# A change to a kernel

A Trainium2 kernel in raw Bass for eight cores. Each change is traced through the code before it is run; then its result is given, and at the end why.

## The inputs

From the reference program:

~~~python
D_MODEL = 1024
BATCH = 1
SEQ = 1024
DEPTH = 1
FOURIER_GROUPS = 8
FOURIER_GROUP_DIM = 128
FOURIER_WIDTH = FOURIER_GROUPS * FOURIER_GROUP_DIM
ATTN_HEAD_DIM = 64
N_HEADS = D_MODEL // (2 * ATTN_HEAD_DIM)
QK_WIDTH = N_HEADS * 2 * ATTN_HEAD_DIM
V_WIDTH = N_HEADS * 2 * ATTN_HEAD_DIM
IN_WIDTH = FOURIER_WIDTH + 2 * QK_WIDTH + V_WIDTH
N_BRANCHES = 2
D_FF = ((-(-8 * D_MODEL // 3) + 255) // 256) * 256
PLE_DIM = 256
Q_BLOCK = 128
RMS_EPS = 1e-6
kernel_name = "hybrid_fnet_diffattn_encoder_block"
_drawn_inputs = setup_inputs
def setup_inputs(seed: int = 0) -> dict:
    key = jax.random.key(seed)
    ks = jax.random.split(key, 24)
    f32 = jnp.float32
    def w(k, shape, fan_in):
        return jax.random.normal(k, shape, f32) * (fan_in ** -0.5)
    def gain(k, shape):
        return 1.0 + 0.02 * jax.random.normal(k, shape, f32)
    L = DEPTH
    return {
        "x": jax.random.normal(ks[0], (BATCH, SEQ, D_MODEL), f32),
        "p": jax.random.normal(ks[1], (DEPTH, BATCH, SEQ, PLE_DIM), f32),
        "g_mix": gain(ks[2], (L, D_MODEL)),
        "w_in": w(ks[3], (L, D_MODEL, IN_WIDTH), D_MODEL),
        "lambda_q1": 0.1 * jax.random.normal(ks[4], (L, ATTN_HEAD_DIM), f32),
        "lambda_k1": 0.1 * jax.random.normal(ks[5], (L, ATTN_HEAD_DIM), f32),
        "lambda_q2": 0.1 * jax.random.normal(ks[6], (L, ATTN_HEAD_DIM), f32),
        "lambda_k2": 0.1 * jax.random.normal(ks[7], (L, ATTN_HEAD_DIM), f32),
        "g_subln": gain(ks[8], (L, 2 * ATTN_HEAD_DIM)),
        "w_fourier_out": w(ks[9], (L, FOURIER_WIDTH, D_MODEL), FOURIER_WIDTH),
        "w_attn_out": w(ks[10], (L, V_WIDTH, D_MODEL), V_WIDTH),
        "w_branch_gate": w(ks[11], (L, D_MODEL, N_BRANCHES * D_MODEL), D_MODEL),
        "b_branch_gate": 0.02 * jax.random.normal(ks[12], (L, N_BRANCHES * D_MODEL), f32),
        "w_o": w(ks[13], (L, D_MODEL, D_MODEL), D_MODEL),
        "g_ffn": gain(ks[14], (L, D_MODEL)),
        "w_ffn_gate": w(ks[15], (L, D_MODEL, D_FF), D_MODEL),
        "w_ffn_up": w(ks[16], (L, D_MODEL, D_FF), D_MODEL),
        "w_ffn_down": w(ks[17], (L, D_FF, D_MODEL), D_FF),
        "g_ple": gain(ks[18], (L, D_MODEL)),
        "w_ple_gate": w(ks[19], (L, D_MODEL, D_MODEL), D_MODEL),
        "w_ple_proj": w(ks[20], (L, PLE_DIM, D_MODEL), PLE_DIM),
        "g_final": gain(ks[21], (D_MODEL,)),
    }
def setup_inputs(seed=0):
    import zlib
    import numpy as np
    out = dict(_drawn_inputs(seed))
    spreads = {}
    factors = {'g_mix': 3.477,
     'lambda_k1': 4.497,
     'lambda_q2': 4.742,
     'g_subln': 6.993,
     'b_branch_gate': 8.0,
     'g_ffn': 4.655,
     'g_ple': 8.0,
     'g_final': 2.75}
    for name, (base, spread) in spreads.items():
        noise = np.random.default_rng([zlib.crc32(name.encode()), seed]).standard_normal(out[name].shape)
        drawn = base * np.exp(spread * noise) if base else spread * noise
        out[name] = __import__('jax').numpy.asarray(drawn.astype(out[name].dtype))
    for name, factor in factors.items():
        out[name] = (out[name] * factor).astype(out[name].dtype)
    return out
~~~

## The kernel

This version passes the check below. Parts that the changes do not touch are left out, as marked.

~~~python
from contextlib import ExitStack
import concourse.bass as bass
from concourse import mybir
F32 = mybir.dt.float32
F32R = mybir.dt.float32r
ALU = mybir.AluOpType
ACT = mybir.ActivationFunctionType
CORES = 8
P = 128
SEQ = 1024
D = 1024
KT = D // P
TT = SEQ // P
HALF = 512
MIRROR = P // 2
GROUPS = 8
HEADS = 8
HD = 64
PAIRS = HEADS // 2
D_FF = 2816
PLE = 256
EPS = 1e-6
LAMBDA_INIT = 0.8 - 0.6
NJ = -(-D_FF // HALF)
FF_WIDTH = [min(HALF, D_FF - HALF * j) for j in range(NJ)]
CHUNK = 1024
HI_SLOTS = 6
RAW_SLOTS = 10
def column_chunks(name, c0, width=HALF):
    per = CHUNK // width
    return [(name, per * q, per, c0, width) for q in range(KT // per)]
def row_chunks(name, first, count):
    return [(name, r, 1, 0, D) for r in range(first, first + count)]
def parts(kind):
    return 4 if kind in "VAO" else 2
def step_weights(s):
    kind, c = s[:2]
    if kind == "PS":
        return [("x", c, 1, 0, D)]
    if kind == "K":
        return column_chunks("w_in", 2 * D + P * c, P) if s[2] == 0 else []
    if kind == "V":
        return column_chunks("w_in", 3 * D + 2 * P * c, 2 * P) if s[2] == 0 else []
    if kind == "D":
        if c >= NJ - 2:
            first, count = {NJ - 2: (4 * c, 2), NJ - 1: (4 * c - 2, 2 + FF_WIDTH[c] // P)}[c]
            return row_chunks("w_ffn_down", first, count) if s[2] == 0 else []
        chunks = row_chunks("w_ffn_down", 4 * c, FF_WIDTH[c] // P)
    elif kind == "PP":
        chunks = row_chunks("w_ple_proj", 0, PLE // P)
    elif kind in ("FG", "FU"):
        chunks = column_chunks({"FG": "w_ffn_gate", "FU": "w_ffn_up"}[kind], HALF * c, FF_WIDTH[c])
    elif kind in COLUMNS:
        name, c0 = COLUMNS[kind]
        chunks = column_chunks(name, c0 + HALF * c)
    else:
        return []
    n = len(chunks) // parts(kind)
    return chunks[n * s[2]:n * (s[2] + 1)]
COLUMNS = {"Q": ("w_in", D), "U": ("w_in", 0), "G": ("w_branch_gate", 0), "F": ("w_fourier_out", 0),
           "A": ("w_attn_out", 0), "O": ("w_o", 0), "PG": ("w_ple_gate", 0)}
FIRST_KEYS = [("K", c, n) for c in range(2) for n in range(2)]
def schedule():
    def unit(kind, c):
        return [(kind, c, n) for n in range(parts(kind))]
    out = FIRST_KEYS + [("PS", t) for t in range(TT - 1)] + [("RT", 0), ("PS", TT - 1)]
    out += [("V", 0, 0), ("AT", 0), ("AT", 1), ("Q", 0, 0), ("Q", 0, 1), ("Q", 1, 0), ("QT", 0), ("Q", 1, 1)]
    out += [("U", 0, 0), ("QT", 1), ("U", 0, 1), ("V", 0, 1), ("U", 1, 0), ("U", 1, 1), ("UT", 0), ("V", 0, 2), ("UT", 1)]
    out += [("G", 0, 0), ("G", 0, 1), ("V", 0, 3), ("CH", 0)]
    out += unit("G", 1) + unit("F", 0) + [("S", 0)] + unit("F", 1)
    for p in range(PAIRS):
        a, b = 2 * p, 2 * p + 1
        if p == 0:
            out += [("T", a, 0), ("S", b), ("T", a, 1)] + unit("G", 2)
        else:
            out += [("V", p, 0), ("T", a, 0), ("S", b), ("T", a, 1), ("V", p, 1), ("V", p, 2)]
        if p < PAIRS - 1:
            out += [("V", p, 3)] if p else []
            out += [("K", a + 2, 0), ("PV", a), ("T", b, 0), ("OS", a), ("K", a + 2, 1), ("ON", a), ("T", b, 1),
                    ("K", b + 2, 0), ("S", a + 2), ("PV", b), ("OS", b), ("K", b + 2, 1), ("ON", b)]
        else:
            out += [("oT", 0), ("V", p, 3), ("A", 0, 0), ("PV", a), ("T", b, 0), ("OS", a), ("A", 0, 1), ("ON", a),
# ... lines 83 to 91 left out
SCHEDULE = schedule()
STEP = {s: i for i, s in enumerate(SCHEDULE)}
STREAM, USER = [], []
FIRST, COUNT = {}, {}
# ... lines 96 to 99 left out
N_CHUNKS = len(STREAM)
STREAM_AT = {j: n for n, j in enumerate(j for j in range(N_CHUNKS) if STREAM[j][0] != "x")}
MERGES = {("A", 0, 3): 0, ("A", 1, 3): 1}
MAKES_CHUNKS = {_s: _after[0][-1] != "T" and _after[0] not in ("CH", "OS", "ON")
                and _after not in MERGES and _second not in MERGES
                for _s, _after, _second in zip(SCHEDULE, SCHEDULE[1:] + [("end",)], SCHEDULE[2:] + [("end",)] * 2)}
TURN = {}
# ... lines 107 to 111 left out
GATES = {("G", 1, 0): 0, ("F", 0, 0): 1, ("A", 1, 1): 2, ("G", 3, 1): 3}
T_AT = {s: n for n, s in enumerate(s for s in SCHEDULE if s[0] == "T")}
K_AT = {s: n for n, s in enumerate(s for s in TURN if s[0] == "K")}
ST_AT = {s: n for n, s in enumerate(s for s in SCHEDULE if s[0] in ("oT", "mT", "x1T", "pT", "gT", "x2T"))}
ST_BANK = {"oT": (2, 3), "mT": (2, 3), "x1T": (0, 1), "pT": (4,), "gT": (6, 7) * 3, "x2T": (6, 7)}
def used_up():
    done, count = {}, 0
    for s in SCHEDULE:
        if s[0] in ("K", "V", "PS"):
            pass
        elif s[:2] == ("D", NJ - 1):
            count += COUNT[(*s[:2], 0)] if s[2] == 1 else 0
        else:
            count += COUNT[s]
        done[s] = count
    return done
USED = used_up()
def last_step(j):
    s = USER[j]
    if s[0] == "K":
        return (*s[:2], 1)
    if s[0] == "V":
        return (*s[:2], 3)
    if s[:2] == ("D", NJ - 1):
        return (*s[:2], 1)
    return s
def freed_by(j):
    s = USER[j]
    if s[0] == "K":
        return "k_done", 2 * s[1] + 2
    if s[0] == "V":
        return "v_done", 4 * s[1] + 4
    if s[0] == "PS":
        return "a_done", s[1] + 1 if s[1] < TT - 1 else TT + 1
    last = last_step(j)
    return "chunk_done", USED[last] - (FIRST[s] + COUNT[s] - 1 - j)
def homes(pool, chunks):
    free = {at: (-1 if step is None else STEP[step], event) for at, step, event in pool}
    out = {}
    for j in chunks:
        at = min(free, key=lambda a: free[a][0])
        out[j] = (at, *free[at])
        free[at] = (STEP[last_step(j)], freed_by(j))
    return out
LAST_S, LAST_V = ("S", HEADS - 1), ("V", PAIRS - 1, 3)
HI_POOL = [(64 + 4 * r, None, None) for r in range(HI_SLOTS)]
RAW_POOL = [(88 + 4 * r, None, None) for r in range(RAW_SLOTS)]
RAW_POOL += [(at, LAST_S, ("score_done", 2 * HEADS)) for at in (184, 188)]
RAW_POOL += [(at, LAST_V, ("v_done", 4 * PAIRS)) for at in (8, 12, 16, 20)]
HI_HOME = homes(HI_POOL, range(N_CHUNKS))
RAW_HOME = homes(RAW_POOL, [j for j in range(N_CHUNKS) if USER[j][0] != "PS"])
def loads(j):
    return sum(RAW_HOME[i][0] == RAW_HOME[j][0] for i in RAW_HOME if i <= j)
def makes_until(s):
    here = STEP[s]
    n = 0
    while n < N_CHUNKS and HI_HOME[n][1] <= here:
        n += 1
    return n
def needed_until(s):
    ahead = SCHEDULE[STEP[s] + 1:STEP[s] + 2]
    return min(makes_until(s), max([0] + [FIRST[a] + COUNT[a] for a in ahead if COUNT[a]]))
def tiles(ap):
    return ap.rearrange("p (f c) -> p f c", c=P)
def encoder_layer(nc, x, xt, p, stream, g_mix, g_cols, lambda_q1, lambda_k1, lambda_q2, lambda_k2, g_subln,
# ... lines 177 to 179 left out
    with ctx:
        arena_bytes = 212736
        ctx.enter_context(nc.sbuf_tensor("arena", [P, arena_bytes // 4], F32))
        base = 16512
        def place(name, at, shape, dt=F32):
            size = 4
            for n in shape[1:]:
                size *= n
            assert at % 32 == 0 and at + size <= arena_bytes, (name, at, size)
            return nc.alloc_sbuf_tensor_at(name, shape, dt, offset=base + at)
        def sem(name):
            return ctx.enter_context(nc.semaphore(name))
        K = 1024
        h_hi = place("h_hi", 0, [P, TT, KT, P], F32R)
        h_lo = place("h_lo", 32 * K, [P, TT, KT, P], F32R)
        w_hi_buf = {at: place(f"w_hi{at}", at * K, [P, CHUNK], F32R) for at, _, _ in HI_POOL}
        w_raw = {at: place(f"w_raw{at}", at * K, [P, CHUNK]) for at, _, _ in RAW_POOL}
        w_lo_buf = {at: place(f"w_lo{at}", at * K, [P, CHUNK], F32R) for at, _, _ in RAW_POOL}
        xt_tiles = [place(f"xt_tile{k}", (144 + 4 * k) * K, [P, SEQ]) for k in range(KT)]
        x_tiles = [place(f"x_tile{t}", (144 + 4 * t) * K, [P, D]) for t in range(TT)]
        xs_lo = [place(f"xs_lo{t}", (144 + 4 * t) * K, [P, D], F32R) for t in range(TT)]
        x_squares = [place(f"x_squares{r}", (128 + 4 * r) * K, [P, D]) for r in range(4)]
        pos_raw = place("pos_raw", 192 * K, [P, TT, P])
        pos_lo = place("pos_lo", 192 * K, [P, TT, P], F32R)
        pos_hi = place("pos_hi", 196 * K, [P, TT, P], F32R)
        q_nat = place("q_nat", 196 * K, [P, D])
        gain_mix = place("gain_mix", 176 * K, [P, D])
        rstd_row = place("rstd_row", 188 * K, [P, SEQ])
        at_hi = place("at_hi", 160 * K, [P, KT, P], F32R)
        at_lo = place("at_lo", 164 * K, [P, KT, P], F32R)
        a_nat = place("a_nat", 172 * K, [P, D])
        u_nat = place("u_nat", 168 * K, [P, D])
        ut = place("ut", 172 * K, [P, GROUPS, P])
        b1_hi = place("b1_hi", 160 * K, [P, GROUPS, P], F32R)
        b2_hi = place("b2_hi", 164 * K, [P, GROUPS, P], F32R)
        b1 = place("b1", 176 * K, [P, GROUPS, P])
        b1_lo = place("b1_lo", 176 * K, [P, GROUPS, P], F32R)
        b2 = place("b2", 196 * K, [P, GROUPS, P])
        b2_lo = place("b2_lo", 196 * K, [P, GROUPS, P], F32R)
        mixed = place("mixed", 168 * K, [P, GROUPS, MIRROR])
        kept = place("kept", 170 * K, [P, GROUPS, MIRROR])
        chan_raw = place("chan_raw", 192 * K, [P, 2, P])
        chan_lo = place("chan_lo", 192 * K, [P, 2, P], F32R)
        chan_hi = place("chan_hi", 193 * K, [P, 2, P], F32R)
        mask = place("mask", 194 * K, [P, MIRROR])
        ft_hi = place("ft_hi", 168 * K, [P, KT, P], F32R)
        ft_lo = place("ft_lo", 172 * K, [P, KT, P], F32R)
        gate_f = place("gate_f", 200 * K, [P, D])
        gate_a = place("gate_a", 196 * K, [P, D])
        gated_f = place("gated_f", 192 * K, [P, D])
        k_hi = [place(f"k_hi{r}", (128 + 8 * r) * K, [P, SEQ], F32R) for r in range(2)]
        k_lo = [place(f"k_lo{r}", (132 + 8 * r) * K, [P, SEQ], F32R) for r in range(2)]
        k_scaled = [place(f"k_scaled{r}", (132 + 8 * r) * K, [P, SEQ]) for r in range(2)]
        v2 = place("v2", 144 * K, [P, TT, 2, 2 * P], F32R)
        probs = [place(f"probs{c}", (160 + 4 * c) * K, [P, SEQ]) for c in range(2)]
        wt_hi = place("wt_hi", 168 * K, [P, TT, P], F32R)
        wt_lo = place("wt_lo", 172 * K, [P, TT, P], F32R)
        distance = place("distance", 176 * K, [P, SEQ])
        q_hi = place("q_hi", 180 * K, [P, HEADS, P], F32R)
        q_lo = place("q_lo", 184 * K, [P, HEADS, P], F32R)
        o_nat = place("o_nat", 200 * K, [P, D])
        ident = place("ident", 204 * K, [P, P])
        sub_gain = place("sub_gain", 204 * K + 512, [P, P])
        lam_rows = place("lam_rows", 205 * K, [P, 4, HD])
        o_part = place("o_part", 205 * K, [P, P])
        o_sum = place("o_sum", 205 * K + 512, [P, P])
        used = [206 * K]
        def column(name, n):
            used[0] += 32 * (-(-n // 8))
            return place(name, used[0] - 32 * (-(-n // 8)), [P, n])
        x_mean, x_rstd, gain_col = column("x_mean", TT), column("x_rstd", TT), column("gain_col", KT)
        row_max, neg_max, exp_sum = column("row_max", 16), column("neg_max", 16), column("exp_sum", 16)
        inv_sum, coef, o_eps = column("inv_sum", HEADS), column("coef", HEADS), column("o_eps", HEADS)
        o_mean, o_rstd = column("o_mean", HEADS), column("o_rstd", HEADS)
        lam_exp, lam_dot, neg_lam = column("lam_exp", 2), column("lam_dot", 2), column("neg_lam", 1)
        q_scale = column("q_scale", HEADS)
        r_mean, r_rstd = column("r_mean", 4), column("r_rstd", 4)
        r_sum, shifted = column("r_sum", 1), column("shifted", TT + HEADS + 3)
        neg_half, eps_col = column("neg_half", 1), column("eps_col", 1)
        x_own = place("x_own", 128 * K, [P, D])
        gain_ffn = place("gain_ffn", 132 * K, [P, D])
        gain_ple = place("gain_ple", 136 * K, [P, D])
        gain_final = place("gain_final", 140 * K, [P, D])
        p_raw = place("p_raw", 180 * K, [P, PLE])
        pt_hi = place("pt_hi", 181 * K, [P, PLE // P, P], F32R)
        pt_lo = place("pt_lo", 182 * K, [P, PLE // P, P], F32R)
        xg = place("xg", 4 * K, [P, D])
        silu = [place(f"silu{r}", (24 + 2 * r) * K, [P, HALF]) for r in range(2)]
        gu = [place(f"gu{r}", (28 + 2 * r) * K, [P, HALF]) for r in range(2)]
        gt_hi = [place(f"gt_hi{r}", (36 + 2 * r) * K, [P, 4, P], F32R) for r in range(2)]
        gt_lo = [place(f"gt_lo{r}", (40 + 2 * r) * K, [P, 4, P], F32R) for r in range(2)]
        ot_hi = place("ot_hi", 36 * K, [P, KT, P], F32R)
        ot_lo = place("ot_lo", 40 * K, [P, KT, P], F32R)
        mt_hi = place("mt_hi", 24 * K, [P, KT, P], F32R)
        mt_lo = place("mt_lo", 28 * K, [P, KT, P], F32R)
        x1t_hi = place("x1t_hi", 44 * K, [P, KT, P], F32R)
        x1t_lo = place("x1t_lo", 48 * K, [P, KT, P], F32R)
        gated_a = place("gated_a", 52 * K, [P, D])
        merged = place("merged", 56 * K, [P, D])
        x1 = place("x1", 60 * K, [P, D])
        x2 = place("x2", 148 * K, [P, D])
        x2t_hi = place("x2t_hi", 152 * K, [P, KT, P], F32R)
        x2t_lo = place("x2t_lo", 156 * K, [P, KT, P], F32R)
        ple = place("ple", 160 * K, [P, D])
        x3 = place("x3", 164 * K, [P, D])
        junk = place("junk", 168 * K, [P, D])
        x3g = place("x3g", 172 * K, [P, D])
        y = place("y", 176 * K, [P, D])
        banks = ctx.enter_context(nc.psum_tensor("banks", [P, 8, HALF], F32))
        def bank(i, lo=0, hi=HALF):
            return banks[:, i, lo:hi]
        def half(n):
            return slice(n * HALF, (n + 1) * HALF)
        own = (slice(0, HD), slice(HD, P))
        x_in = [sem(f"x_in{t}") for t in range(TT)]
        xt_in = [sem(f"xt_in{k}") for k in range(KT)]
        gain_in, col_in, ident_ld, pos_ld = sem("gain_in"), sem("col_in"), sem("ident_ld"), sem("pos_ld")
        lam_in, q_scale_ld, sub_in = sem("lam_in"), sem("q_scale_ld"), sem("sub_in")
        distance_ld, chan_ld, late_in = sem("distance_ld"), sem("chan_ld"), sem("late_in")
        bias_in = [sem(f"bias_in{n}") for n in range(2)]
        raw_in = {at: sem(f"raw_in{at}") for at in w_raw}
        w_hi, w_lo, chunk_done = sem("w_hi"), sem("w_lo"), sem("chunk_done")
        x_sq, x_inv = sem("x_sq"), sem("x_inv")
        pool_ready, shift_done = sem("pool_ready"), sem("shift_done")
        n_hi, n_lo, rstd_turned, rstd_ready = sem("n_hi"), sem("n_lo"), sem("rstd_turned"), sem("rstd_ready")
        pos_hid, pos_lod = sem("pos_hid"), sem("pos_lod")
        a_done, a_copied = sem("a_done"), sem("a_copied")
        k_done, v_done, turn_read = sem("k_done"), sem("v_done"), sem("turn_read")
        k_scaleds, k_his, k_los, v_his = sem("k_scaleds"), sem("k_his"), sem("k_los"), sem("v_his")
        q_tp, q_his, q_los = sem("q_tp"), sem("q_his"), sem("q_los")
        lam_dots, lam_exped, lam_ready, sub_ready = sem("lam_dots"), sem("lam_exped"), sem("lam_ready"), sem("sub_ready")
        score_done, biased, max_ready, exped = sem("score_done"), sem("biased"), sem("max_ready"), sem("exped")
        inv_done, coef_done, diff_done = sem("inv_done"), sem("coef_done"), sem("diff_done")
        t_done, t_his, t_los = sem("t_done"), sem("t_his"), sem("t_los")
        pv_done, o_parted, o_summed = sem("pv_done"), sem("o_parted"), sem("o_summed")
        o_sq, o_inv, o_done = sem("o_sq"), sem("o_inv"), sem("o_done")
        at_done, at_hid, at_lod = sem("at_done"), sem("at_hid"), sem("at_lod")
        chan_hid, chan_lod, ut_done, ut_copied = sem("chan_hid"), sem("chan_lod"), sem("ut_done"), sem("ut_copied")
        fold_step, b_done, b_hid = sem("fold_step"), sem("b_done"), sem("b_hid")
        b1_lod, b2_lod = sem("b1_lod"), sem("b2_lod")
        ch_done, ft_hid, ft_lod = sem("ch_done"), sem("ft_hid"), sem("ft_lod")
        st_done, st_his, st_los = sem("st_done"), sem("st_his"), sem("st_los")
        sig_done, gated, m_done, xg_done = sem("sig_done"), sem("gated"), sem("m_done"), sem("xg_done")
        x_added, r_sq, r_summed, r_inv = sem("x_added"), sem("r_sq"), sem("r_summed"), sem("r_inv")
        silu_done, gu_done, d_half = sem("silu_done"), sem("gu_done"), sem("d_half")
        ple_sig, ple_mul, x3_done, x3g_done = sem("ple_sig"), sem("ple_mul"), sem("x3_done"), sem("x3g_done")
        y_done = [sem(f"y_done{n}") for n in range(2)]
        out_stored = sem("out_stored")
        block = ctx.enter_context(nc.Block())
        def ge(eng, s, value):
            if value > 0:
                eng.wait_ge(s, value)
        def product_done(s):
            kind, c = s[:2]
            if kind == "K":
                return k_done, 2 * c + s[2] + 1
            if kind == "V":
                return v_done, 4 * c + s[2] + 1
            if s == ("D", NJ - 1, 0):
                return d_half, 1
            return chunk_done, USED[s]
        signal = {"k_done": k_done, "v_done": v_done, "a_done": a_done, "chunk_done": chunk_done,
                  "score_done": score_done}
        def key_bank(s):
            return bank(2 + s[2]) if s[1] == 1 else turn_bank(TURN[s])
        gates = (gate_f, gate_a)
        def turn_of(s):
            return TURN.get(s, TURN.get(s[:2]))
        def turn_bank(turn):
            return bank(6 + turn % 2)
        def pair_tiles(ap):
            return ap.rearrange("p (t e) -> p t e", e=2 * P)
        def st_width(s):
            return {"pT": PLE // P, "gT": FF_WIDTH[s[1]] // P if s[0] == "gT" else 0}.get(s[0], 4)
        def st_dst(s):
            kind, n = s
            part = slice(4 * n, 4 * n + 4)
# ... lines 357 to 364 left out
            if kind == "gT":
                return gt_hi[n % 2][:, 0:st_width(s), :], gt_lo[n % 2][:, 0:st_width(s), :]
            return x2t_hi[:, part, :], x2t_lo[:, part, :]
        def st_bank(s):
            return bank(ST_BANK[s[0]][s[1]], 0, P * st_width(s))
        @block.sync
        def _(sp):
            def load_chunk(j):
                at, _, event = RAW_HOME[j]
                if event:
                    sp.wait_ge(signal[event[0]], event[1])
                sp.dma_start(w_raw[at][:], stream[STREAM_AT[j]]).then_inc(raw_in[at], 16)
            def load_bias(n, gate):
                sp.dma_start(gate[:], b_branch_gate[:, n * D:(n + 1) * D].to_broadcast([P, D])).then_inc(bias_in[n], 16)
            def load_late():
                sp.wait_ge(score_done, 2 * HEADS)
                sp.dma_start(x_own[:], x[0]).then_inc(late_in, 16)
                sp.dma_start(gain_ffn[:], g_ffn.to_broadcast([P, D])).then_inc(late_in, 16)
                sp.dma_start(p_raw[:], p).then_inc(late_in, 16)
                sp.dma_start(gain_ple[:], g_ple.to_broadcast([P, D])).then_inc(late_in, 16)
                sp.dma_start(gain_final[:], g_final.rearrange("(a d) -> a d", a=1).to_broadcast([P, D]))\
                    .then_inc(late_in, 16)
            def load_channels():
                sp.wait_ge(a_done, TT + 1)
                sp.dma_start(chan_raw[:], chan_in).then_inc(chan_ld, 16)
                sp.dma_start(mask[:], mask_in).then_inc(chan_ld, 16)
            def load_distance():
                sp.wait_ge(ch_done, 2)
                sp.dma_start(distance[:], distance_in).then_inc(distance_ld, 16)
                load_bias(1, gate_a)
            sp.dma_start(gain_col[:], g_cols).then_inc(col_in, 16)
            keys0, keys1 = FIRST["K", 0, 0], FIRST["K", 1, 0]
            load_chunk(keys0)
            for k in range(KT):
                sp.dma_start(xt_tiles[k][:], xt[k]).then_inc(xt_in[k], 16)
                if k == 0:
                    load_chunk(keys1)
            sp.dma_start(ident[:], ident_in).then_inc(ident_ld, 16)
            for t in range(TT):
                if t == 4:
                    sp.dma_start(pos_raw[:], pos_in).then_inc(pos_ld, 16)
                sp.wait_ge(n_lo, t + 1)
                sp.dma_start(x_tiles[t][:], x[t]).then_inc(x_in[t], 16)
            early = [(STEP["PS", TT - 1], load_channels), (STEP["CH", 0], load_distance), (STEP[LAST_S], load_late)]
            for n, j in enumerate(sorted(set(RAW_HOME) - {keys0, keys1})):
                while early and RAW_HOME[j][1] >= early[0][0]:
                    early.pop(0)[1]()
                load_chunk(j)
                if n == 2:
                    sp.dma_start(gain_mix[:], g_mix.to_broadcast([P, D])).then_inc(gain_in, 16)
                    sp.dma_start(q_scale[:], q_scale_in).then_inc(q_scale_ld, 16)
                    sp.dma_start(sub_gain[:], g_subln.to_broadcast([P, P])).then_inc(sub_in, 16)
                    for r, lam in enumerate((lambda_q1, lambda_k1, lambda_q2, lambda_k2)):
                        sp.dma_start(lam_rows[:, r, :], lam.to_broadcast([P, HD])).then_inc(lam_in, 16)
                    load_bias(0, gate_f)
            for n in range(2):
                sp.wait_ge(y_done[n], 1)
                sp.dma_start(out[:, half(n)], y[:, half(n)]).then_inc(out_stored, 16)
            sp.wait_ge(out_stored, 32)
        @block.gpsimd
        def _(pool):
            shifts = [0]
            def inverse_rms(rstd, mean, eps, done):
                n = shifts[0] = shifts[0] + 1
                nc.gpsimd.tensor_tensor(shifted[:, n - 1:n], mean, eps, ALU.add).then_inc(shift_done, 1)
                pool.wait_ge(shift_done, n)
                nc.gpsimd.tensor_tensor(rstd, shifted[:, n - 1:n], neg_half[:], ALU.pow).then_inc(done, 1)
            nc.gpsimd.memset(neg_half[:], -0.5).then_inc(pool_ready, 1)
            nc.gpsimd.memset(eps_col[:], EPS).then_inc(pool_ready, 1)
            pool.wait_ge(pool_ready, 2)
            for t in range(TT):
                pool.wait_ge(x_sq, t + 1)
                inverse_rms(x_rstd[:, t:t + 1], x_mean[:, t:t + 1], eps_col[:], x_inv)
            pool.wait_ge(sub_in, 16)
            nc.gpsimd.tensor_scalar(sub_gain[:], sub_gain[:], 1.0 - LAMBDA_INIT, None, ALU.mult)\
                .then_inc(sub_ready, 1)
            for s in SCHEDULE:
                kind, c = s[:2]
                if kind == "OS":
                    pool.wait_ge(o_sq, c + 1)
                    inverse_rms(o_rstd[:, c:c + 1], o_mean[:, c:c + 1], o_eps[:, c:c + 1], o_inv)
                elif s == ("UT", 1):
                    pool.wait_ge(chan_hid, 1)
                    nc.gpsimd.tensor_tensor(chan_lo[:], chan_raw[:], chan_hi[:].bitcast(F32), ALU.subtract)\
                        .then_inc(chan_lod, 1)
                elif s in (("x1T", 1), ("x2T", 1)):
                    n = 0 if kind == "x1T" else 1
                    pool.wait_ge(r_sq, n + 1)
                    inverse_rms(r_rstd[:, n:n + 1], r_mean[:, n:n + 1], eps_col[:], r_inv)
            pool.wait_ge(r_sq, 3)
            nc.gpsimd.tensor_tensor(r_sum[:], r_mean[:, 2:3], eps_col[:], ALU.add).then_inc(r_summed, 1)
            pool.wait_ge(r_summed, 1)
            pool.wait_ge(r_sq, 4)
            inverse_rms(r_rstd[:, 2:3], r_mean[:, 3:4], r_sum[:], r_inv)
        @block.scalar
        def _(act):
            made = [0]
            def chunk_hi(j):
                at, _, event = HI_HOME[j]
                if event:
                    act.wait_ge(signal[event[0]], event[1])
                if USER[j][0] == "PS":
                    t = USER[j][1]
                    act.wait_ge(x_inv, t + 1)
                    nc.scalar.activation(w_hi_buf[at][:], x_tiles[t][:], ACT.Copy, scale=x_rstd[:, t:t + 1])\
                        .then_inc(w_hi, 1)
                else:
                    act.wait_ge(raw_in[RAW_HOME[j][0]], 16 * loads(j))
                    nc.scalar.copy(w_hi_buf[at][:], w_raw[RAW_HOME[j][0]][:]).then_inc(w_hi, 1)
            def his_until(n):
                for j in range(made[0], n):
                    chunk_hi(j)
                made[0] = max(made[0], n)
            def square(src, dst, mean, done, width=D):
                nc.scalar.activation(dst, src, ACT.Square, scale=width ** -0.5, accum_out=mean).then_inc(done, 1)
            def square_x(t):
                act.wait_ge(x_in[t], 16)
                square(x_tiles[t][:], x_squares[t % 4][:], x_mean[:, t:t + 1], x_sq)
            def turned_hi(k):
                act.wait_ge(xt_in[k], 16)
                nc.scalar.activation(h_hi[:, :, k, :], xt_tiles[k][:].rearrange("p (t n) -> p t n", n=P), ACT.Copy,
                                     scale=gain_col[:, k:k + 1]).then_inc(n_hi, 1)
            def keys_hi(s):
                c, part = s[1], half(s[2])
                act.wait_ge(turn_read, TURN[s] + 1)
                nc.scalar.copy(k_hi[c % 2][:, part], k_scaled[c % 2][:, part]).then_inc(k_his, 1)
# ... lines 491 to 589 left out
                    act.wait_ge(r_inv, 2)
                    nc.scalar.activation(ple[:, half(c)], bank(2 + c), ACT.Sigmoid, scale=r_rstd[:, 1:2])\
                        .then_inc(ple_sig, 1)
                his_until(makes_until(s) if MAKES_CHUNKS[s] else needed_until(s))
            for n in range(2):
                act.wait_ge(x3_done, n + 1)
                square(x3[:, half(n)], junk[:, half(n)], r_mean[:, 2 + n:3 + n], r_sq)
            act.wait_ge(r_inv, 3)
            act.wait_ge(x3g_done, 1)
            nc.scalar.activation(y[:, half(0)], x3g[:, half(0)], ACT.Copy, scale=r_rstd[:, 2:3]).then_inc(y_done[0], 1)
        @block.vector
        def _(dve):
            made = [0]
            def lo_part(dst, src, hi):
                return nc.vector.tensor_tensor(dst, src, hi.bitcast(F32), ALU.subtract)
            def chunk_lo(j):
                hi = w_hi_buf[HI_HOME[j][0]][:]
                dve.wait_ge(w_hi, j + 1)
                if USER[j][0] == "PS":
                    t = USER[j][1]
                    nc.vector.scalar_tensor_tensor(xs_lo[t][:], x_tiles[t][:], x_rstd[:, t:t + 1], hi.bitcast(F32),
                                                   ALU.mult, ALU.subtract).then_inc(w_lo, 1)
                else:
                    at = RAW_HOME[j][0]
                    lo_part(w_lo_buf[at][:], w_raw[at][:], hi).then_inc(w_lo, 1)
            def los_until(n):
                for j in range(made[0], n):
                    chunk_lo(j)
                made[0] = max(made[0], n)
            def turned_lo(k):
                dve.wait_ge(n_hi, k + 1)
                nc.vector.scalar_tensor_tensor(h_lo[:, :, k, :], xt_tiles[k][:].rearrange("p (t n) -> p t n", n=P),
                                               gain_col[:, k:k + 1], h_hi[:, :, k, :].bitcast(F32),
                                               ALU.mult, ALU.subtract).then_inc(n_lo, 1)
            def keys_scaled(s):
                c, part = s[1], half(s[2])
                dve.wait_ge(*product_done(s))
                nc.vector.tensor_tensor(k_scaled[c % 2][:, part], key_bank(s), rstd_row[:, part], ALU.mult)\
                    .then_inc(turn_read, 1)
            def keys_lo(s):
                c, part = s[1], half(s[2])
                dve.wait_ge(k_his, K_AT[s] + 1)
                lo_part(k_lo[c % 2][:, part], k_scaled[c % 2][:, part], k_hi[c % 2][:, part]).then_inc(k_los, 1)
            def queries(c):
                dve.wait_ge(q_scale_ld, 16)
                dve.wait_ge(chunk_done, USED["Q", c, 1])
                nc.vector.scalar_tensor_tensor(
                    tiles(q_nat[:, half(c)]), tiles(turn_bank(TURN["Q", c])), x_rstd[:, 0:1],
                    q_scale[:, 4 * c:4 * c + 4].unsqueeze(2).broadcast_to([P, 4, P]), ALU.mult, ALU.mult)\
                    .then_inc(turn_read, 1)
            def query_los(c):
                dve.wait_ge(q_his, c + 1)
                heads = slice(4 * c, 4 * c + 4)
                lo_part(q_lo[:, heads, :], tiles(bank(4 + c)), q_hi[:, heads, :]).then_inc(q_los, 1)
            los_until(1)
            dve.wait_ge(col_in, 16)
            for k in range(KT):
                turned_lo(k)
                if k == 0:
                    los_until(2)
            dve.wait_ge(pos_hid, 1)
            lo_part(pos_lo[:], pos_raw[:], pos_hi[:]).then_inc(pos_lod, 1)
            los_until(7)
            def diff(h):
                sum0, sum1 = exp_sum[:, 2 * h:2 * h + 1], exp_sum[:, 2 * h + 1:2 * h + 2]
                col = slice(h, h + 1)
                dve.wait_ge(exped, 2 * h + 2)
                nc.vector.reciprocal(inv_sum[:, col], sum1).then_inc(inv_done, 1)
                nc.vector.scalar_tensor_tensor(o_eps[:, col], sum0, EPS, sum0, ALU.mult, ALU.mult)
                dve.wait_ge(inv_done, h + 1)
                nc.vector.scalar_tensor_tensor(coef[:, col], sum0, neg_lam[:], inv_sum[:, col], ALU.mult, ALU.mult)\
                    .then_inc(coef_done, 1)
                dve.wait_ge(coef_done, h + 1)
                nc.vector.scalar_tensor_tensor(probs[0][:], probs[1][:], coef[:, col], probs[0][:],
                                               ALU.mult, ALU.add).then_inc(diff_done, 1)
            def fold():
                cos, sin = ut[:, :, 0:MIRROR], ut[:, :, MIRROR:P]
                m = mask[:].unsqueeze(1).broadcast_to([P, GROUPS, MIRROR])
                nc.vector.tensor_tensor(b2[:, :, MIRROR:P], sin, m, ALU.mult).then_inc(fold_step, 1)
                nc.vector.tensor_tensor(mixed[:], cos, m, ALU.mult).then_inc(fold_step, 1)
                nc.vector.tensor_copy(b1[:, :, 0:MIRROR], cos)
                dve.wait_ge(fold_step, 2)
                nc.vector.tensor_tensor(kept[:], sin, b2[:, :, MIRROR:P], ALU.subtract).then_inc(fold_step, 1)
                dve.wait_ge(fold_step, 3)
                nc.vector.tensor_tensor(b1[:, :, MIRROR:P], mixed[:], kept[:], ALU.add).then_inc(b_done, 1)
                nc.vector.tensor_scalar(b2[:, :, 0:MIRROR], b2[:, :, MIRROR:P], -1.0, None, ALU.mult)\
                    .then_inc(b_done, 1)
            for s in SCHEDULE:
                kind, c = s[:2]
                if kind == "K" and c >= 2:
                    keys_scaled(s)
                elif kind == "RT":
                    dve.wait_ge(rstd_ready, 2)
                    for keys in FIRST_KEYS:
                        keys_scaled(keys)
                elif s == ("PS", TT - 1):
                    for keys in FIRST_KEYS:
                        keys_lo(keys)
                    dve.wait_ge(gain_in, 16)
                    dve.wait_ge(a_done, TT + 1)
                    for n in range(2):
                        nc.vector.tensor_tensor(a_nat[:, half(n)], bank(4 + n), gain_mix[:, half(n)], ALU.mult)\
                            .then_inc(a_copied, 1)
                elif kind == "Q" and s[2] == 1:
                    queries(c)
                elif s == ("G", 0, 0):
                    for n, (src, hi, lo, done) in enumerate(((b1, b1_hi, b1_lo, b1_lod), (b2, b2_hi, b2_lo, b2_lod))):
                        dve.wait_ge(b_hid, n + 1)
                        lo_part(lo[:], src[:], hi[:]).then_inc(done, 1)
# ... lines 699 to 823 left out
            nc.vector.tensor_scalar(y[:, half(1)], x3g[:, half(1)], r_rstd[:, 2:3], None, ALU.mult).then_inc(y_done[1], 1)
        @block.tensor
        def _(pe):
            def passes(out_ap, a_hi, a_lo, b_hi, b_lo, first, last):
                for q, (a, b) in enumerate(((a_hi, b_hi), (a_hi, b_lo), (a_lo, b_hi))):
                    ins = nc.tensor.matmul(out_ap, a, b, start=first and q == 0, stop=last and q == 2)
                return ins
            def chunk(j, width):
                pe.wait_ge(w_hi, j + 1)
                pe.wait_ge(w_lo, j + 1)
                lo = xs_lo[USER[j][1]] if USER[j][0] == "PS" else w_lo_buf[RAW_HOME[j][0]]
                return [b[:].rearrange("p (k n) -> p k n", n=width) for b in (w_hi_buf[HI_HOME[j][0]], lo)]
            def columns(s, out_ap, a_hi, a_lo, width=HALF):
                per = CHUNK // width
                for q in range(COUNT[s]):
                    hi, lo = chunk(FIRST[s] + q, width)
                    for i in range(per):
                        k = per * (COUNT[s] * s[2] + q) + i
                        ins = passes(out_ap, a_hi[:, k, :], a_lo[:, k, :], hi[:, i, :], lo[:, i, :],
                                     k == 0, k == KT - 1)
                    ins.then_inc(chunk_done, 1)
            def transposes(out_bank, src, n, done):
                for f in range(n):
                    ins = nc.tensor.transpose(bank(out_bank, f * P, (f + 1) * P), src[:, f * P:(f + 1) * P], ident[:])
                ins.then_inc(done, 1)
            own_hi, own_lo = h_hi[:, 0, :, :], h_lo[:, 0, :, :]
            def turn_starts(s):
                if s[0] in "KV" or s[2] == 0:
                    ge(pe, turn_read, turn_of(s) - 1)
            def keys(s):
                c, n = s[1:]
                hi, lo = chunk(FIRST["K", c, 0], P)
                toks = slice(4 * n, 4 * n + 4)
                for k in range(KT):
                    ins = passes(tiles(turn_bank(TURN[s])), hi[:, k, :], lo[:, k, :], h_hi[:, toks, k, :],
                                 h_lo[:, toks, k, :], k == 0, k == KT - 1)
                ins.then_inc(k_done, 1)
            def first_keys():
                weights = [[b[:].rearrange("p (k n) -> p k n", n=P) for b in
                            (w_hi_buf[HI_HOME[j][0]], w_lo_buf[RAW_HOME[j][0]])]
                           for j in (FIRST["K", 0, 0], FIRST["K", 1, 0])]
                for k in range(KT):
                    pe.wait_ge(n_hi, k + 1)
                    for part, rows in ((0, h_hi), (1, h_hi), (0, h_lo)):
                        if part == 0 and rows is h_lo:
                            pe.wait_ge(n_lo, k + 1)
                        for s in FIRST_KEYS:
                            c, n = s[1:]
                            if k == 0 and n == 0 and rows is h_hi:
                                pe.wait_ge(w_lo if part else w_hi, FIRST["K", c, 0] + 1)
                            ins = nc.tensor.matmul(tiles(key_bank(s)), weights[c][part][:, k, :],
                                                   rows[:, 4 * n:4 * n + 4, k, :], start=k == 0 and part == 0 and rows is h_hi,
                                                   stop=k == KT - 1 and rows is h_lo)
                            if k == KT - 1 and rows is h_lo:
                                ins.then_inc(k_done, 1)
            def position_sums(t):
                pe.wait_ge(pos_lod, 1)
                hi, lo = chunk(FIRST["PS", t], D)
                for n in range(2):
                    ins = passes(bank(4 + n), pos_hi[:, t, :], pos_lo[:, t, :], hi[:, 0, half(n)], lo[:, 0, half(n)],
                                 t == 0, t == TT - 1)
                    if t == TT - 1 or n == 1:
                        ins.then_inc(a_done, 1)
            def rstd_turns():
                pe.wait_ge(ident_ld, 16)
                pe.wait_ge(x_inv, TT)
                for t in range(TT):
                    ins = nc.tensor.transpose(bank(t // 4, t % 4 * P, (t % 4 + 1) * P),
                                              x_rstd[:, t:t + 1].broadcast_to([P, P]), ident[:])
                    if t % 4 == 3:
                        ins.then_inc(rstd_turned, 1)
            first_keys()
            for s in SCHEDULE:
                kind, c = s[:2]
                if s in FIRST_KEYS:
                    continue
                if turn_of(s) is not None:
                    turn_starts(s)
                if kind == "K":
                    keys(s)
                elif kind == "RT":
                    rstd_turns()
                elif kind == "PS":
                    position_sums(c)
                elif kind == "V":
                    parts = [chunk(FIRST[kind, c, 0] + q, 2 * P) for q in range(2)]
                    for i in range(2):
                        t = 2 * s[2] + i
                        for k in range(KT):
                            hi, lo = parts[k // 4]
                            ins = passes(turn_bank(TURN[s])[:, 2 * P * i:2 * P * (i + 1)], h_hi[:, t, k, :],
                                         h_lo[:, t, k, :], hi[:, k % 4, :], lo[:, k % 4, :], k == 0, k == KT - 1)
                    ins.then_inc(v_done, 1)
                elif kind == "AT":
                    pe.wait_ge(a_copied, c + 1)
                    pe.wait_ge(rstd_ready, 2)
                    transposes(c, a_nat[:, half(c)], 4, at_done)
                elif kind == "U":
                    pe.wait_ge(at_lod, 2)
                    columns(s, turn_bank(TURN["U", c]), at_hi, at_lo)
                elif kind == "Q":
                    columns(s, turn_bank(TURN["Q", c]), own_hi, own_lo)
                elif kind == "QT":
                    pe.wait_ge(turn_read, TURN["Q", c] + 1)
                    pe.wait_ge(a_copied, 2)
                    transposes(4 + c, q_nat[:, half(c)], 4, q_tp)
                elif kind == "UT":
                    pe.wait_ge(turn_read, TURN["U", c] + 1)
                    transposes(2 + c, u_nat[:, half(c)], 4, ut_done)
                elif kind == "G":
                    columns(s, turn_bank(TURN["G", c]), own_hi, own_lo)
                elif kind == "CH":
                    pe.wait_ge(b1_lod, 1)
                    pe.wait_ge(b2_lod, 1)
                    pe.wait_ge(chan_lod, 1)
                    for n in range(2):
                        groups = slice(4 * n, 4 * n + 4)
                        for trig, (hi, lo) in enumerate(((b1_hi, b1_lo), (b2_hi, b2_lo))):
                            ins = passes(tiles(bank(n)), chan_hi[:, trig, :], chan_lo[:, trig, :], hi[:, groups, :],
                                         lo[:, groups, :], trig == 0, trig == 1)
                        ins.then_inc(ch_done, 1)
                elif kind == "F":
                    pe.wait_ge(ft_lod, 2)
                    columns(s, turn_bank(TURN["F", c]), ft_hi, ft_lo)
                elif kind == "S":
                    if c == 0:
# ... lines 950 to 955 left out
                    for n in range(2):
                        for m, (q, part) in enumerate(((q_hi, 0), (q_hi, 1), (q_lo, 0))):
                            for i, rows in enumerate(own):
                                ins = nc.tensor.matmul(bank(2 * i + n), q[rows, c, :], keys_of[part][rows, half(n)],
                                                       start=m == 0, stop=m == 2)
                                if n == 1 and m == 2:
# ... lines 962 to 967 left out
                elif kind == "PV":
# ... lines 969 to 972 left out
                    for k in range(TT):
                        wide = [(tiles(bank(5, 0, 2 * P)), wt_hi[:, k, :], v2[:, k, :, e])]
                        narrow = [(bank(5, 0, P), wt_lo[:, k, :], v2[:, k, 0, e])]
                        for q, (dst, w, v) in enumerate(narrow + wide if k == TT - 1 else wide + narrow):
                            ins = nc.tensor.matmul(dst, w, v, start=k == q == 0, stop=k == TT - 1 and q == 1)
                    ins.then_inc(pv_done, 1)
                elif kind == "A":
# ... lines 980 to 1053 left out
VECTORS = ["g_mix", "lambda_q1", "lambda_k1", "lambda_q2", "lambda_k2", "g_subln", "b_branch_gate",
           "g_ffn", "g_ple", "g_final"]
def core_tokens(c):
    near = [MIRROR * c + i for i in range(MIRROR)]
    return near + [SEQ - k if k else SEQ // 2 for k in near]
def token_order(c):
    mine = core_tokens(c)
    return mine + [t for t in range(SEQ) if t not in set(mine)]
# ... lines 1062 to 1078 left out
def kernel(**inputs):
# ... lines 1080 to 1099 left out
    args = [nc.dram_tensor(n, a.shape, _mybir.dt.from_np(a.dtype), kind="ExternalInput").ap()
            for n, a in maps[0].items()]
    args.append(nc.dram_tensor("out_0_dram", (P, D), _mybir.dt.float32, kind="ExternalOutput").ap())
# ... lines 1103 to 1109 left out
~~~

## The check

Each version is built for the chip and then run in the instruction-level simulator with its race detector on. The run must end, and the outputs must be finite and agree with the reference within bounds. A version can fail by a data race, a semaphore race, a deadlock, NaN or inf, wrong values, a read of memory that it has not written, or a refusal by the build. The simulator fills memory that was never written with NaN and refuses most reads of bytes that still belong to an earlier tile. The race detector takes semaphore waits and drains, with what follows from them, as order. Queue order serves between TensorE's matmuls and transposes, except in the row-tile case below; on another engine it does not order a compute instruction's write after an earlier compute instruction's read, whatever the distance. It also counts as data races, when nothing orders them, two engines on one PSUM bank and 32-partition quadrant, reads included; two matmuls from different row tiles of one tiling mode into one bank and quadrant; and two Pool instructions in which different Q7 cores both read or both write the same 16 partitions, the cores being counted from each operand's start partition. A wait on an engine's compute instruction covers its earlier compute instructions. Most reads of SBUF or PSUM bytes last written under another tensor's name are refused, padding included.

## Change 1, to the kernel above

~~~diff
--- before.py
+++ after.py
@@ -25,6 +25,7 @@
 FF_WIDTH = [min(HALF, D_FF - HALF * j) for j in range(NJ)]
 CHUNK = 1024
 HI_SLOTS = 6
+IDLE_TURNS = 28
 RAW_SLOTS = 10
 def column_chunks(name, c0, width=HALF):
     per = CHUNK // width
@@ -238,6 +239,7 @@
         q_hi = place("q_hi", 180 * K, [P, HEADS, P], F32R)
         q_lo = place("q_lo", 184 * K, [P, HEADS, P], F32R)
         o_nat = place("o_nat", 200 * K, [P, D])
+        zeros = place("zeros", 200 * K, [P, HALF], F32R)
         ident = place("ident", 204 * K, [P, P])
         sub_gain = place("sub_gain", 204 * K + 512, [P, P])
         lam_rows = place("lam_rows", 205 * K, [P, 4, HD])
@@ -299,6 +301,7 @@
         bias_in = [sem(f"bias_in{n}") for n in range(2)]
         raw_in = {at: sem(f"raw_in{at}") for at in w_raw}
         w_hi, w_lo, chunk_done = sem("w_hi"), sem("w_lo"), sem("chunk_done")
+        zeros_set = sem("zeros_set")
         x_sq, x_inv = sem("x_sq"), sem("x_inv")
         pool_ready, shift_done = sem("pool_ready"), sem("shift_done")
         n_hi, n_lo, rstd_turned, rstd_ready = sem("n_hi"), sem("n_lo"), sem("rstd_turned"), sem("rstd_ready")
@@ -641,6 +644,7 @@
                 dve.wait_ge(q_his, c + 1)
                 heads = slice(4 * c, 4 * c + 4)
                 lo_part(q_lo[:, heads, :], tiles(bank(4 + c)), q_hi[:, heads, :]).then_inc(q_los, 1)
+            nc.vector.memset(zeros[:].bitcast(F32), 0.0).then_inc(zeros_set, 1)
             los_until(1)
             dve.wait_ge(col_in, 16)
             for k in range(KT):
@@ -892,6 +896,9 @@
                                               x_rstd[:, t:t + 1].broadcast_to([P, P]), ident[:])
                     if t % 4 == 3:
                         ins.then_inc(rstd_turned, 1)
+            pe.wait_ge(zeros_set, 1)
+            for _ in range(IDLE_TURNS):
+                nc.tensor.matmul(bank(0), zeros[:, 0:P], zeros[:], start=True, stop=True)
             first_keys()
             for s in SCHEDULE:
                 kind, c = s[:2]
~~~

### Trace

1. The diff, in order.
- `IDLE_TURNS = 28`: a loop count.
- `zeros = place("zeros", 200 * K, [P, HALF], F32R)`: 2048 bytes per partition at 200K.
- `zeros_set`: one new semaphore.
- Vector: `nc.vector.memset(zeros[:].bitcast(F32), 0.0).then_inc(zeros_set, 1)`, ahead of `los_until(1)`.
- Tensor: `pe.wait_ge(zeros_set, 1)`, then 28 matmuls from `zeros` into `bank(0)`, ahead of `first_keys()`, with no increment.

2. Placement. `zeros` covers arena bytes 204800 to 206848. `at % 32` is 0 and the end lies below 212736, so `place` asserts nothing. The same bytes belong to `o_nat` (200K, 4096 bytes) and to `gate_f` (200K, 4096 bytes). `ident` begins at 204K and is clear of it. The arena does not grow.

3. Operands. Stationary is [128, 128], moving is [128, 512], output is 512 fp32 columns, one 2 KiB bank, within the Trainium skill's limit for one matmul. The memset writes 4-byte elements to SBUF, all 512 columns, under the name `zeros`. Whether the build objects to the F32 bitcast in front of an F32R read is not shown by any line; the Trainium skill does not say.

4. Is the first read of `zeros` ordered after its write? The memset raises `zeros_set` to 1 on completion, and the tensor engine waits for 1. It is the only increment, so the value has one meaning. The memset waits for nothing, so no cycle arises.

5. Does bank 0 clash? `first_keys` for c = 1 uses banks 2 and 3, for c = 0 `turn_bank`, which is 6 or 7. The next printed user of bank 0 is `rstd_turns` on the same engine, whose transposes for t = 0..3 overwrite all 512 columns. PSUM writes of matmuls land in issue order by the Trainium skill's page on PSUM. Every dummy has `start=True`, and the result is 0 and unread. A later reader of bank 0 waits on a later tensor instruction, which covers these. Closed.

6. Who writes 200K next? `load_bias(0, gate_f)` on the sync queue: a DMA into `gate_f[:]`, 4096 bytes, issued at `n == 2` of the chunk loop. Its first 2048 bytes are those of `zeros`. What does sync wait for before it?
- `load_chunk(keys0)` and `load_chunk(keys1)`: fresh slots, event None.
- The loop over t: `sp.wait_ge(n_lo, t + 1)`, from 1 at t = 0 through 4 at t = 3 to 8 at t = 7.
- n = 0, 1, 2: ten raw slots start at -1 and the keys take two, so the next three chunks also get step -1 and event None. `RAW_HOME[j][1] >= early[0][0]` is false for -1, so `load_channels`, with its `a_done` wait, has not run.
- `gain_mix`, `q_scale`, `sub_gain` and the four `lam_rows` loads: no waits.
So the strongest wait is `n_lo >= 8`.

7. Against the memset: `n_lo` is raised by Vector instructions after the memset, and a wait on an engine's compute instruction covers its earlier compute instructions. Write after write is ordered.

8. Does `n_lo >= 8` also cover the 28 tensor reads? `turned_lo(k)` waits for `n_hi >= k + 1`; `turned_hi(k)` waits for `xt_in[k]`. Part of the Scalar prologue is left out; could it wait on the tensor engine before raising `n_hi` to 8? The first tensor increment in the program is `k_done`, sent only at `k == KT - 1` with rows `h_lo`, after `pe.wait_ge(n_hi, 8)` and `pe.wait_ge(n_lo, 8)`. The 28 matmuls increment nothing. No tensor signal can therefore precede `n_lo = 8`, whatever the unseen Scalar lines say; a wait there would be a deadlock in the passing code too. The reverse direction gives no help: the tensor engine's own wait on `n_lo` stands after the dummies and orders them before nothing on sync.

9. The result is a write after read without order: 28 matmuls read bytes 200K to 202K, and the `gate_f` DMA writes them with only Vector, Scalar and DMA events behind it. The dummies will probably finish long before that DMA in time, but the detector counts waits, not time.

10. The other alias, `o_nat`, is written in the attention steps, far behind waits on tensor results, so it adds nothing. `rstd_ready` and `a_copied` keep their counts.

11. Weighing. Deadlock, wrong values and unwritten reads found no support; the F32R bitcast remains a small build risk. The unordered pair `zeros` read against `gate_f` load exists on every schedule. The forecast is a data race.

Verdict before the run: it fails with a data race (chance of passing: 6 in 100).

### Result

The version failed with a data race.

~~~text
RaceCondition: Single-core race (core 0)
WRITE(gate_f_142) without proper synchronization with prior op READ(zeros_160) which is PE instruction #28, but this WRITE is only synchronized with PE instructions through #0. The current op is SDMA packets on HWDGE queue of SP (qSPDynamicHW) engines 0,1,2,3,4,5,6,7,8,9,10,11,12,13,14,15 (#31 on engine 0).
Prior Instruction I-2313 :  PE Matmult out=[dt.float32@banks_set:[[4096, 128], [1, 512]]] in=[dt.float32r@zeros_160_set:[[512, 128], [1, 512]], dt.float32r@zeros_160_set:[[512, 128], [1, 128]]] start_tensor_calc=True stop_tensor_calc=True tile_size=(128, 128) tile_position=(0, 0) 
Current Instruction I-262 :  SP DMACopy out=[dt.float32@gate_f_142_set:[[1024, 128], [1, 1024]]] in=[dt.float32@in_b_branch_gate_dram_set:[[0, 128], [1, 1024]]] queue=qSPDynamicHW mode=Copy oob_is_err=True cce_op=AluOpType.bypass single_packet=False ant_dge_precooked=True  update:S[bias_in0]+=16
~~~

## Trying a fix

Steps 6 to 9 found it: `WRITE(gate_f_142)` is `load_bias(0, gate_f)`, ordered only by `n_lo`, and `READ(zeros_160)` at PE #28 is the last dummy. Sync can wait on a later PE increment. Moving `zeros` would need 2048 free bytes; the columns leave 960.

~~~diff
--- before.py
+++ after.py
@@ -420,4 +420,5 @@
                     for r, lam in enumerate((lambda_q1, lambda_k1, lambda_q2, lambda_k2)):
                         sp.dma_start(lam_rows[:, r, :], lam.to_broadcast([P, HD])).then_inc(lam_in, 16)
+                    sp.wait_ge(k_done, 1)
                     load_bias(0, gate_f)
             for n in range(2):
~~~

The first `k_done` comes from `first_keys()`, after all 28 dummies, so the wait covers their reads. It needs only the two key chunks, `xt_tiles` and `gain_col`, all loaded earlier by sync, so no cycle is expected; the later `k_done` increments follow in tensor order. No space is added. The bank 0 reuse looked ordered in step 5. The left-out writes of `o_nat` are the small remaining risk. Chance of passing: 93 in 100.

The patched version passed the check.

The run confirms the cause for the simulator; the patched version was not run on a chip. The patch cures the fault and keeps all 28 dummies. It gives up the overlap of that bias load, and of every load after it on sync, with the dummies and with the first key matmuls up to the one that first raises `k_done`. "Moving `zeros` would need 2048 free bytes" is false: another alias can serve, such as `q_lo` at 184K, whose raw load waits for `score_done` and whose Vector write waits for `q_his`.

## Why change 1 failed

The deciding rule is the check's: a write needs semaphore order after an earlier read on another engine, and order after the scratch tile's writer does not supply it. Before the change no tensor instruction read these bytes ahead of the bias load, so sync needed no tensor wait there.

The order is missing on a chip as well. By the code, though, a dummy that read gate bias would only put another product in bank 0, which nothing reads before `rstd_turns` refills its 512 columns, and `gate_f` is not altered. So only the checker objects (chip not run). The patch adds real order between the dummies and the load, but by the same argument it changes no output.

The trace in hindsight. The forecast of the trace was right. Steps 6 and 8 decided it, and both hold: the waits ahead of the load reach `n_lo >= 8`, and no tensor increment can precede that value.

Step 3's doubt about the F32R bitcast is settled for this build, since the program reached the simulator, and the patched version passed with it. Step 10 on `o_nat` rested partly on left-out lines; the pass found no race there. Step 8 named the left-out Scalar prologue and closed it by an argument that does not need it.

To carry over. When a new scratch tile is placed over a buffer that a DMA fills later, list the waits before that DMA and check that they order it, directly or through other waits, after the last new read, not merely after the write of the scratch tile.
